# A change to a kernel

A Trainium2 kernel in Tile for eight cores. Each change is traced through the code before it is run; then its result is given, and at the end why.

## The inputs

From the reference program:

~~~python
D_MODEL = 2048
BATCH = 1
SEQ = 256
DEPTH = 1
HEAD_DIM = 64
N_HEADS_TOTAL = D_MODEL // HEAD_DIM
MIX_WIDTH = N_HEADS_TOTAL * HEAD_DIM
N_NSA_HEADS = N_HEADS_TOTAL // 2
N_FOX_HEADS = N_HEADS_TOTAL - N_NSA_HEADS
NSA_GQA = 4
N_NSA_KV = N_NSA_HEADS // NSA_GQA
CMP_BLOCK = 32
CMP_STRIDE = 16
CMP_HIDDEN = 2 * HEAD_DIM
SLC_BLOCK = 64
SLC_TOP_N = 16
WINDOW = 512
Q_BLOCK = 128
SLC_Q_BLOCK = 64
REL_BUCKETS = 32
REL_MAX_DIST = 128
N_GROUPS = 4
EXPERTS_PER_GROUP = 8
N_EXPERTS = N_GROUPS * EXPERTS_PER_GROUP
EXPERT_TOP_K = 2
EXPERT_FF = D_MODEL // 4
NORM_EPS = 1e-6
NEG_INF = -1e30
FORCE_BONUS = 1e4
NSA_Q_COLS = N_NSA_HEADS * HEAD_DIM
NSA_KV_COLS = N_NSA_KV * HEAD_DIM
NSA_GATE_COLS = N_NSA_HEADS * 3
FOX_COLS = N_FOX_HEADS * HEAD_DIM
IN_SPLIT_SIZES = (NSA_Q_COLS,) + (NSA_KV_COLS,) * 6 + (NSA_GATE_COLS, FOX_COLS, FOX_COLS, FOX_COLS, N_FOX_HEADS)
IN_COLS = sum(IN_SPLIT_SIZES)
kernel_name = 'hybrid_nsa_fox_hmoe'
~~~

The reference program's inputs, by name, type and shape, before any split over the cores:

~~~text
x: bfloat16 [1, 256, 2048]
attn_norm_w: bfloat16 [1, 2048]
w_in: bfloat16 [1, 2048, 5696]
cmp_pe_k: bfloat16 [1, 32, 64]
cmp_pe_v: bfloat16 [1, 32, 64]
cmp_k_w1: bfloat16 [1, 2048, 128]
cmp_k_w2: bfloat16 [1, 128, 64]
cmp_v_w1: bfloat16 [1, 2048, 128]
cmp_v_w2: bfloat16 [1, 128, 64]
rel_bias_table: bfloat16 [32, 16]
fox_forget_b: bfloat16 [1, 16]
nsa_out_norm_w: bfloat16 [1, 1024]
fox_out_norm_w: bfloat16 [1, 1024]
w_out: bfloat16 [1, 2048, 2048]
ffn_norm_w: bfloat16 [1, 2048]
router_group_w: bfloat16 [1, 2048, 4]
router_group_b: bfloat16 [1, 4]
router_expert_w: bfloat16 [1, 2048, 32]
router_expert_b: bfloat16 [1, 32]
expert_w_gate: bfloat16 [1, 32, 2048, 512]
expert_w_up: bfloat16 [1, 32, 2048, 512]
expert_w_down: bfloat16 [1, 32, 512, 2048]
final_norm_w: bfloat16 [2048]
~~~

## The kernel

This version passes the check below. Parts that the changes do not touch are left out, as marked.

~~~python
import ml_dtypes
import numpy as np
import concourse.bass as bass
from concourse import mybir
from concourse.libnrt import PhysicalAddress, get_dma_mask_from_physical, logical_to_physical_core_id
AF = mybir.ActivationFunctionType
ALU = mybir.AluOpType
AX = mybir.AxisListType
f32 = mybir.dt.float32
bf = mybir.dt.bfloat16
f16 = mybir.dt.float16
u16 = mybir.dt.uint16
u32 = mybir.dt.uint32
i32 = mybir.dt.int32
CORES = ("core_a", "core_b", "hbm")
GROUPS = [list(range(8))]
EPS = 1e-6
NEG = -1e30
BUCKET_START = [0, 1, 2, 3, 4, 5, 6, 7, 8, 9, 10, 11, 12, 13, 14, 15, 16, 19, 21, 24, 27, 31, 35, 40, 46, 52, 59, 67, 77, 87, 99, 113]
CAP = 64
def input_shard_spec():
    return {
        "w_out": (None, None, CORES),
        "router_group_w": (None, CORES, None),
        "router_expert_w": (None, CORES, None),
        "expert_w_gate": (None, CORES, None, None),
        "expert_w_up": (None, CORES, None, None),
        "expert_w_down": (None, CORES, None, None),
    }
def bucket_onehot():
    t = np.zeros((33, 512), np.float32)
    for k in range(512):
        d = 255 - k
        b = 32 if d < 0 else max(i for i, s in enumerate(BUCKET_START) if d >= s)
        t[b, k] = 1.0
    return t.astype(ml_dtypes.bfloat16)
def kernel(tc, ins, outs, dump=None):
# ... lines 38 to 41 left out
    V, A, P, T, SP = nc.vector, nc.scalar, nc.gpsimd, nc.tensor, nc.sync
    win = ins["w_in"][0].rearrange("(k p) n -> p k n", p=128)
    xin = ins["x"][0].rearrange("(b p) d -> p b d", p=128)
    KB = 1024
    SLOT = 16 * KB
    LATE = 4 * SLOT
    sync_dep = mybir.DependencyInfo(mybir.DependencyClass.Sync, mybir.DependencyReason.DATA)
    order_dep = mybir.DependencyInfo(mybir.DependencyClass.NoSync, mybir.DependencyReason.DATA)
    class Paced:
        def __init__(self, depth, after=()):
            self.depth, self.sent, self.after = depth, [], after
        def __call__(self, out, in_):
            d = SP.dma_start(out=out, in_=in_)
            n = len(self.sent)
            for a in ([self.sent[-1]] if n else [p.sent[-1] for p in self.after]):
                tc.add_manual_dep(d.ins, a.ins.name, order_dep, reason="bulk load order")
            for a in ([self.sent[-self.depth]] if n >= self.depth else [p.sent[n - self.depth] for p in self.after]):
                tc.add_manual_dep(d.ins, a.ins.name, sync_dep, reason="bulk load pacing")
            self.sent.append(d)
            return d
    def wview(name, e):
        return ins[name][0, e].rearrange("(k p) n -> p k n", p=128)
    with tc.sbuf_pool(name="big", bufs=1) as big, tc.sbuf_pool(name="keep", bufs=1) as kp, \
            tc.sbuf_pool(name="work", bufs=2) as wk, tc.psum_pool(name="ps", bufs=2) as ps:
        def bank(tag, bufs, dtype=f32, cols=None):
            cols = cols or (512 if dtype == f32 else 1024)
            return ps.tile([128, cols], dtype, tag=tag, bufs=bufs, name=tag)
        ones = kp.tile([128, 128], f32, name="ones")
        V.memset(ones[:], 1.0)
        idf = kp.tile([128, 128], f32, name="idf")
        P.affine_select(out=idf[:], in_=ones[:], pattern=[[1, 128]], compare_op=ALU.is_equal, fill=0.0, base=0, channel_multiplier=-1)
        idb = kp.tile([128, 128], bf, name="idb")
        V.tensor_copy(idb[:], idf[:])
        tab = kp.tile([33, 16], bf, name="tab")
        V.memset(tab[32:33, :], NEG)
        A.dma_start(out=tab[0:32, :], in_=ins["rel_bias_table"][:, :])
        oh = kp.tile([33, 512], bf, name="oh")
        A.dma_start(out=oh[:], in_=nc.inline_tensor(bucket_onehot(), name="bucket_onehot")[:, :])
        pe = kp.tile([16, 2, 128], bf, name="pe")
        P.dma_start(out=pe[:, 0, :], in_=ins["cmp_pe_k"][0].rearrange("(k l) d -> k (l d)", l=2))
        P.dma_start(out=pe[:, 1, :], in_=ins["cmp_pe_v"][0].rearrange("(k l) d -> k (l d)", l=2))
        w2k = kp.tile([128, 2, 64], bf, name="w2k")
        w2v = kp.tile([128, 64], bf, name="w2v")
# ... lines 85 to 87 left out
        vrow = kp.tile([32, 128], bf, name="vrow")
        A.dma_start(out=vrow[0:16, :], in_=ins["attn_norm_w"][0].rearrange("(r c) -> r c", c=128))
        A.dma_start(out=vrow[16:32, :], in_=ins["ffn_norm_w"][0].rearrange("(r c) -> r c", c=128))
        arena = big.tile([128, 5 * SLOT // 2], bf, name="arena", offset=LATE)
        def late(shape, dtype, off):
            n = int(np.prod(shape[1:])) * mybir.dt.size(dtype) // 2
            v = arena[0:shape[0], off // 2:off // 2 + n]
            if dtype != bf:
                v = v.bitcast(dtype)
            if len(shape) == 3:
                v = v.rearrange("p (a b) -> p a b", a=shape[1])
            elif len(shape) == 4:
                v = v.rearrange("p (a b c) -> p a b c", a=shape[1], b=shape[2])
            return v
# ... lines 102 to 105 left out
        tab4 = kp.tile([33, 4], bf, name="tab4")
        V.tensor_copy(tab4[:], tab[:, bass.ds(grp * 4, 4)])
        fps = bank("m", 2)
        T.matmul(fps[0:4, :], tab4[:], oh[:], start=True, stop=True)
        frow = kp.tile([4, 512], bf, name="frow")
        V.tensor_copy(frow[:], fps[0:4, :])
        scr = nc.dram_tensor("bias_rows", [4, 512], bf)
# ... lines 113 to 115 left out
        vT = kp.tile([128, 32], f32, name="vT")
        V.tensor_copy(vT[:], vps[:, 0:32])
        ss = kp.tile([128, 2, 2], f32, name="ss")
# ... lines 119 to 135 left out
        epst = kp.tile([128, 1], f32, name="epst")
        V.memset(epst[:], EPS)
        nhalf = kp.tile([128, 8], f32, name="nhalf")
        P.memset(nhalf[:], -0.5)
        def rsqrt_mean(out, ss, n, w):
            V.tensor_scalar(out=out, in0=ss, scalar1=1.0 / n, scalar2=EPS, op0=ALU.mult, op1=ALU.add)
            parts = out.shape[0]
            P.tensor_tensor(out=out, in0=out, in1=nhalf[0:parts, 0:w], op=ALU.pow)
        rstd = kp.tile([128, 2], f32, name="rstd")
        V.tensor_reduce(out=rstd[:], in_=ss[:], axis=AX.X, op=ALU.add)
        rsqrt_mean(rstd[:], rstd[:], 2048, 2)
        diag = late([128, 2, 128], f32, 20 * KB)
        rps = bank("m", 2)
        for b in range(2):
            V.tensor_scalar(out=diag[:, b, :], in0=idf[:], scalar1=rstd[:, b:b + 1], scalar2=None, op0=ALU.mult)
            T.matmul(rps[:, b * 128:(b + 1) * 128], ones[:], diag[:, b, :], start=True, stop=True)
        rbc = kp.tile([128, 256], f32, name="rbc")
        V.tensor_copy(rbc[:], rps[:, 0:256])
        rbcb = kp.tile([128, 256], bf, name="rbcb")
        V.memset(rbcb[:], 0.0)
        rbq = kp.tile([128, 256], f32, name="rbq")
        V.tensor_scalar(out=rbq[:], in0=rbc[:], scalar1=0.125, scalar2=None, op0=ALU.mult)
        pay1a = kp.tile([128, 260], f16, name="pay1a")
        pay1b = kp.tile([128, 260], f16, name="pay1b")
        wout = late([128, 16, 256], bf, 63 * KB)
        def slot(i):
            return late([128, 16, 512], bf, (i - 4) * SLOT) if i >= 4 else big.tile([128, 16, 512], bf, name=f"slot{i}", offset=i * SLOT)
        wg, wu = zip(*[(slot(2 * e), slot(2 * e + 1)) for e in range(4)])
        wdp = [late([128, 16, 512], bf, 4 * SLOT)] + [big.tile([128, 16, w], bf, name=f"wd{n}", offset=o) for n, w, o in (
# ... lines 165 to 179 left out
        EARLY = 32
        def proj_T(pst, lhs):
            for k in range(16):
                T.matmul(pst[:, 0:256], lhs(k), xT[:, k, :], start=k == 0, stop=k == 15)
        def proj_tok(pst, w, n, b):
            for k in range(16):
                T.matmul(pst[:, 0:n], xT[:, k, b * 128:(b + 1) * 128], w[:, k, 0:n], start=k == 0, stop=k == 15)
        def load_rest(paced):
            paced(wout[:], ins["w_out"][0].rearrange("(k p) n -> p k n", p=128))
            for o, i in stream[:EARLY]:
                paced(o, i)
        def load_more(paced):
            for o, i in stream[EARLY:EARLY + 8]:
                paced(o, i)
            arm_last.append(paced)
        arm_last = []
        def exp_rows(S, pr, su):
            nm = wk.tile([128, 2], f32, name="nm", bufs=4)
            V.tensor_reduce(out=nm[:, 1:2], in_=S[:, 0:256], axis=AX.X, op=ALU.max, negate=True)
            V.tensor_reduce(out=nm[:, 0:1], in_=S[:, 256:384], axis=AX.X, op=ALU.max, negate=True)
            A.activation(out=pr[:, 0:256], in_=S[:, 0:256], func=AF.Exp, bias=nm[:, 1:2], accum_out=su[:, 1:2])
            A.activation(out=pr[:, 256:384], in_=S[:, 256:384], func=AF.Exp, bias=nm[:, 0:1], accum_out=su[:, 0:1])
        def scaled_transpose(pr, gs, i, on_dve):
            dg = wk.tile([128, 2, 128], f16, name="dg", bufs=4)
            for b in range(2):
                V.tensor_scalar(out=dg[:, b, :], in0=idh[:], scalar1=gs[:, b:b + 1], scalar2=None, op0=ALU.mult)
            pt = bank("pt", 2)
            T.matmul(pt[:, 0:128], pr[:, 256:384], dg[:, 0, :], start=True, stop=True)
            T.matmul(pt[:, 128:256], pr[:, 0:128], dg[:, 1, :], start=True, stop=True)
            T.matmul(pt[:, 256:384], pr[:, 128:256], dg[:, 1, :], start=True, stop=True)
            pts = late([128, 384], f16, 40 * KB + 768 * i)
            if on_dve:
# ... lines 212 to 215 left out
        def pv_T(O, j, hh, v0, v1, pts, start, stop):
            rows = slice(64 * hh, 64 * hh + 64)
            T.matmul(O[rows, j * 256:(j + 1) * 256], v0, pts[:, 0:256], start=start, stop=False)
            T.matmul(O[rows, j * 256 + 128:(j + 1) * 256], v1, pts[:, 256:384], start=False, stop=stop)
        def finish_heads(O, nw, j):
            pay, sq = (pay1a, pay1b)[j], late([128, 256], f32, (20 + j) * KB)
            A.activation(out=sq[:], in_=O[:, j * 256:(j + 1) * 256], func=AF.Square)
            V.tensor_scalar(out=pay[:, 0:256], in0=O[:, j * 256:(j + 1) * 256], scalar1=nw[:, j:j + 1], scalar2=None, op0=ALU.mult)
            sps = bank("m", 2)
            for b in range(2):
                T.matmul(sps[:, b:b + 1], sq[:, b * 128:(b + 1) * 128], ones[:, 0:1], start=True, stop=True)
            V.tensor_copy(pay[:, 256:260].bitcast(f32), sps[:, 0:2])
        def warm(n, after=None):
            wp = bank("m", 2)
            for i in range(n):
                m = T.matmul(wp[:, 0:256], idb[:], rbcb[:], start=True, stop=True)
                if after is not None and i == 0:
                    tc.add_manual_dep(m.ins, after.ins.name, sync_dep, reason="warm up")
        idh = kp.tile([128, 128], f16, name="idh")
        V.tensor_copy(idh[:], idf[:])
        def compress_hidden(w, w1, i):
# ... lines 237 to 239 left out
            kkT = wk.tile([128, 256], f16, name=f"kkT{i}", bufs=1)
# ... lines 241 to 245 left out
            peT = wk.tile([128, 16], bf, name=f"peT{i}", bufs=1)
# ... lines 247 to 254 left out
            hs = wk.tile([128, 15], f32, name=f"hs{i}", bufs=1)
            A.activation(out=hs[:], in_=hps[:, 0:15], func=AF.Exp, scale=-1.0)
            V.tensor_scalar(out=hs[:], in0=hs[:], scalar1=1.0, scalar2=None, op0=ALU.add)
            V.reciprocal(hs[:], hs[:])
            hid = wk.tile([128, 15], f16, name=f"hid{i}", bufs=1)
            V.tensor_tensor(out=hid[:], in0=hs[:], in1=hps[:, 0:15], op=ALU.mult)
            yield hid
        O = bank("o", 1)
        UU = late([128, 384], bf, 57344)
        MM = late([128, 256], bf, 61184)
# ... lines 265 to 268 left out
        payv = kp.tile([16, 64], f16, name="payv")
        V.memset(payv[:], 0.0)
        pcT = kp.tile([16, 4, 256], f16, name="pcT")
        nwf = kp.tile([128, 2], f32, name="nwf")
        anti = wk.tile([128, 128], bf, name="anti", bufs=1)
        val = wk.tile([128, 1], f32, name="val", bufs=1)
        pc = wk.tile([128, 8, 16], f16, name="pc", bufs=1)
        ksw = [wk.tile([128, 256], f16, name=f"ksw{i}", bufs=1) for i in range(2)]
        su = wk.tile([128, 8, 2], f32, name="su", bufs=1)
        ig = wk.tile([128, 2, 12], f32, name="ig", bufs=1)
        gs = wk.tile([128, 4, 2, 2], f32, name="gs", bufs=1)
        sc = wk.tile([128, 8, 15], f32, name="sc", bufs=1)
        mc = wk.tile([128, 8], f32, name="mc", bufs=1)
        su2 = wk.tile([128, 4, 2], f32, name="su2", bufs=1)
        gs2 = wk.tile([128, 4, 2], f32, name="gs2", bufs=1)
# ... lines 284 to 287 left out
        def scores2(h):
            j, hh = h // 2, h % 2
            rows = slice(64 * hh, 64 * hh + 64)
            S = bank("s", 3)
            T.matmul(S[:, 0:384], nlb[:, h, :], UU[:], start=True, stop=False)
            T.matmul(S[:, 0:384], nlb[:, 8 + h, :], UU[:], start=False, stop=False)
            T.matmul(S[:, 128:256], nlb[:, 4 + h, :], UU[:, 0:128], start=False, stop=False)
            T.matmul(S[:, 128:256], nlb[:, 12 + h, :], UU[:, 0:128], start=False, stop=False)
            T.matmul(S[:, 128:384], idb[:], MM[:], start=False, stop=False)
            T.matmul(S[:, 0:256], qT2[rows, j, 128:256], kT2[rows, j, 0:256], start=False, stop=False)
            T.matmul(S[:, 256:384], qT2[rows, j, 0:128], kT2[rows, j, 0:128], start=False, stop=True)
            exp_rows(S, prs2[:, h, :], su2[:, h, :])
            V.tensor_scalar(out=gs2[:, h, :], in0=su2[:, h, :], scalar1=1e-30, scalar2=None, op0=ALU.max)
            V.reciprocal(gs2[:, h, :], gs2[:, h, :])
        def attend2(h):
            pts = scaled_transpose(prs2[:, h, :], gs2[:, h, :], h, h % 2 == 1)
            pv_T(O, h // 2, h % 2, vf[:, 0, h * 64:(h + 1) * 64], vf[:, 1, h * 64:(h + 1) * 64], pts, True, True)
        wv2 = late([128, 16, 260], bf, 40 * KB)
        with tc.If(role < 1) as cond:
            nw = wk.tile([128, 2], bf, name="nw", bufs=1)
# ... lines 308 to 315 left out
            TT = late([128, 4, 256], bf, 60 * KB)
# ... lines 317 to 329 left out
            bc = wk.tile([128, 8], bf, name="bc", bufs=1)
            V.memset(bc[:], NEG)
            P.affine_select(out=val[:], in_=ones[:, 0:1], pattern=[[0, 1]], compare_op=ALU.is_ge, fill=0.0, base=-31, channel_multiplier=1)
            kcz = wk.tile([128, 2, 15], f16, name="kcz", bufs=1)
# ... lines 334 to 346 left out
            def scores(i):
                h, br = i // 2, i % 2
                j, hh = h // 2, h % 2
                rows = slice(64 * hh, 64 * hh + 64)
                kT = ksw[(hh + br) % 2]
                S = bank("s", 3)
                T.matmul(S[:, 0:256], anti[:], TT[:, h, :], start=True, stop=False)
                T.matmul(S[:, 256:384], anti[:], TT[:, h, 128:256], start=False, stop=False)
                T.matmul(S[:, 0:256], qT[rows, j, 128:256], kT[rows, 0:256], start=False, stop=False)
                T.matmul(S[:, 256:384], qT[rows, j, 0:128], kT[rows, 0:128], start=False, stop=True)
                exp_rows(S, prs[:, i, :], su[:, i, :])
            gl = wk.tile([128, 2, 12], f32, name="gl", bufs=1)
# ... lines 359 to 362 left out
            A.activation(out=ig[:], in_=gl[:], func=AF.Exp, scale=-1.0)
            V.tensor_scalar(out=ig[:], in0=ig[:], scalar1=1.0, scalar2=None, op0=ALU.add)
            gv = ig[:].rearrange("p b (h r) -> p h r b", r=3)
            def norms(h):
                g = gs[:, h]
                V.tensor_scalar(out=g, in0=su[:, 2 * h:2 * h + 2], scalar1=1e-30, scalar2=None, op0=ALU.max)
                V.tensor_tensor(out=g, in0=g, in1=gv[:, h, 1:3, :], op=ALU.mult)
                V.reciprocal(g, g)
            def turn(i):
                pts[i] = scaled_transpose(prs[:, i, :], gs[:, i // 2, i % 2, :], i, i % 4 == 3)
# ... lines 373 to 382 left out
            cps = bank("m", 2)
            T.matmul(cps[:, 0:15], w2k[:].rearrange("p a b -> p (a b)"), hid[:], start=True, stop=True)
            for hh in range(2):
                V.tensor_copy(kcz[64 * hh:64 * hh + 64, hh, :], cps[64 * hh:64 * hh + 64, 0:15])
# ... lines 387 to 394 left out
            for hh in range(2):
                for j in range(2):
                    h = 2 * j + hh
                    sl = scv[:, hh, j]
                    T.matmul(sl[:, 1, 0:14], anti[:], TT[:, h, 31:31 + 16 * 14].rearrange("p (c s) -> p c s", s=16)[:, :, 0], start=True, stop=False)
                    T.matmul(sl[:, 1, 14:15], anti[:], TT[:, h, 255:256], start=False, stop=False)
                    T.matmul(sl[:, 1, 0:15], qT[:, j, 128:256], kcz[:, hh, :], start=False, stop=True)
                    T.matmul(sl[:, 0, 0:6], anti[:], TT[:, h, 159:159 + 16 * 6].rearrange("p (c s) -> p c s", s=16)[:, :, 0], start=True, stop=False)
                    T.matmul(sl[:, 0, 6:7], anti[:], TT[:, h, 255:256], start=False, stop=False)
                    T.matmul(sl[:, 0, 7:15], idb[:], bc[:], start=False, stop=False)
                    T.matmul(sl[:, 0, 0:15], qT[:, j, 0:128], kcz[:, hh, :], start=False, stop=True)
            turn(2)
            scores(5)
# ... lines 408 to 412 left out
        with cond.Else():
            nw2 = wk.tile([128, 2], bf, name="nw2", bufs=1)
            SP.dma_start(out=nw2[:], in_=ins["fox_out_norm_w"][0, bass.ds(grp * 256, 256)].rearrange("(j p) -> p j", p=128))
            fbb = wk.tile([128, 4], bf, name="fbb", bufs=1)
# ... lines 417 to 444 left out
            z = wk.tile([128, 2, 4], f32, name="z", bufs=1)
            for b in range(2):
                pst = bank("pt", 2)
                for k in range(16):
                    T.matmul(pst[:, 0:4], xT[:, k, b * 128:(b + 1) * 128], wv2[:, k, 256:260], start=k == 0, stop=k == 15)
                V.scalar_tensor_tensor(out=z[:, b, :], in0=pst[:, 0:4], scalar=rstd[:, b:b + 1], in1=fbb[:], op0=ALU.mult, op1=ALU.add)
            comp = compress_hidden(wvc, w1v, 1)
            az = wk.tile([128, 2, 4], f32, name="az", bufs=1)
# ... lines 453 to 455 left out
            V.tensor_scalar(out=z[:], in0=z[:], scalar1=-1.0, scalar2=0.0, op0=ALU.mult, op1=ALU.max)
            V.tensor_tensor(out=z[:], in0=z[:], in1=az[:], op=ALU.add)
            nl = wk.tile([128, 2, 2, 4], bf, name="nl", bufs=1)
            V.tensor_copy(nl[:, 0, :, :], z[:])
# ... lines 460 to 465 left out
            cps = bank("m", 2)
            T.matmul(cps[0:15, 0:64], hid[:], w2v[:], start=True, stop=True)
            V.tensor_copy(payv[0:15, :], cps[0:15, 0:64])
        io = kp.tile([128, CAP], f32, name="io")
        P.iota(io[:], pattern=[[1, CAP]], base=0, channel_multiplier=0, allow_small_or_imprecise_dtypes=True)
        iof = kp.tile([128, 32], f32, name="iof")
        P.iota(iof[:], pattern=[[1, 32]], base=0, channel_multiplier=0, allow_small_or_imprecise_dtypes=True)
        iog = kp.tile([128, 32], f32, name="iog")
        P.iota(iog[:], pattern=[[1, 4], [0, 8]], base=0, channel_multiplier=0, allow_small_or_imprecise_dtypes=True)
        iol = kp.tile([128, 4], f32, name="iol")
        V.tensor_copy(iol[:], iof[:, bass.ds(pid * 4, 4)])
        us = kp.tile([128, 128], f32, name="us")
        P.affine_select(out=us[:], in_=ones[:], pattern=[[1, 128]], compare_op=ALU.is_gt, fill=0.0, base=0, channel_multiplier=-1)
        usb = kp.tile([128, 128], bf, name="usb")
        V.tensor_copy(usb[:], us[:])
        oneb = kp.tile([128, 128], bf, name="oneb")
        V.memset(oneb[:], 1.0)
        LG = kp.tile([128, 2, 8], f32, name="LG")
        V.memset(LG[:], NEG)
        g8 = kp.tile([128, 2, 8], f32, name="g8")
        gi = kp.tile([128, 2, 8], u32, name="gi")
        gif = kp.tile([128, 2], f32, name="gif")
        e8 = kp.tile([128, 2, 8], f32, name="e8")
        ei = kp.tile([128, 2, 8], u32, name="ei")
        eif = kp.tile([128, 2, 2], f32, name="eif")
        blk = kp.tile([128, 128], f32, name="blk")
        V.tensor_reduce(out=blk[:, 0:32], in_=idf[:].rearrange("q (j t) -> q t j", t=32), axis=AX.X, op=ALU.add)
        for j in range(1, 4):
            V.tensor_copy(blk[:, 32 * j:32 * j + 32], blk[:, 0:32])
        rest = Paced(4, arm_last)
        rv = kp.tile([16, 8, 64], f16, name="rv")
        with tc.collective(replica_groups=GROUPS, shared_outs=[rv[:]], sems=1) as cc:
            inc = cc.remote_dma_broadcast_einops(rv[:], payv[:], remote_sem=cc.sems[0], repeat="R p f -> S p R f")
            cc.wait_inc(cc.sems[0], inc, acquire=[rv[:]])
        with tc.If(role < 1) as cond:
            load_rest(lds[0])
            turn(3)
            scores(6)
            load_more(lds[0])
            V.tensor_reduce(out=mc[:], in_=sc[:], axis=AX.X, op=ALU.add)
            mcv = mc[:].rearrange("p (hh j b) -> p hh j b", hh=2, b=2)
            ic = ig[:].rearrange("p b (j hh r) -> p hh j b r", hh=2, r=3)
# ... lines 508 to 531 left out
            vc = wk.tile([16, 64], f16, name="vc", bufs=1)
            V.tensor_copy(vc[:], rv[:, bass.ds(grp * 2 + 1, 1), :].rearrange("p o d -> p (o d)"))
            for h in range(4):
                j, hh = h // 2, h % 2
                T.matmul(O[64 * hh:64 * hh + 64, j * 256:(j + 1) * 256], vc[:], pcT[:, h, :], start=False, stop=j == 1)
        with cond.Else():
            load_rest(lds[1])
            scores2(2)
# ... lines 540 to 550 left out
        def share(pairs, **kw):
            with tc.collective(replica_groups=GROUPS, shared_outs=[d for d, _ in pairs], sems=len(pairs)) as cc:
                incs = [cc.remote_dma_broadcast_einops(d, x, remote_sem=q, repeat="R p f -> S p R f") for (d, x), q in zip(pairs, cc.sems)]
                for (d, _), q, inc in zip(pairs, cc.sems, incs):
                    cc.wait_inc(q, inc, acquire=[d])
        r1a = late([128, 8, 260], f16, 71 * KB)
        r1b = late([128, 8, 260], f16, 71 * KB + 4160)
        share([(r1a[:].bitcast(u16), pay1a[:].bitcast(u16)), (r1b[:].bitcast(u16), pay1b[:].bitcast(u16))])
        warm(8)
        xsl = kp.tile([128, 2, 256], bf, name="xsl")
        P.dma_start(out=xsl[:], in_=xin[:, :, bass.ds(pid * 256, 256)])
        fns = kp.tile([128, 2], bf, name="fns")
        P.dma_start(out=fns[:], in_=ins["ffn_norm_w"][0, bass.ds(pid * 256, 256)].rearrange("(j p) -> p j", p=128))
        fnf = kp.tile([128, 2], f32, name="fnf")
        V.tensor_copy(fnf[:], fns[:])
        wrb = kp.tile([128, 2, 36], bf, name="wrb")
        P.dma_start(out=wrb[:, :, 0:4], in_=ins["router_group_w"][0].rearrange("(c p) n -> p c n", p=128))
        P.dma_start(out=wrb[:, :, 4:36], in_=ins["router_expert_w"][0].rearrange("(c p) n -> p c n", p=128))
        wrf = kp.tile([128, 2, 36], f32, name="wrf")
        V.tensor_copy(wrf[:], wrb[:])
        rbias = kp.tile([128, 36], bf, name="rbias")
# ... lines 572 to 575 left out
        st = kp.tile([128, 2, 2], f32, name="st")
        sta = kp.tile([128, 2, 2], f32, name="sta")
        for t, r in ((sta, r1a), (st, r1b)):
            V.tensor_reduce(out=t[:], in_=r[:, :, 256:260].bitcast(f32).rearrange("p (g r) b -> p r b g", r=2), axis=AX.X, op=ALU.add)
        V.tensor_tensor(out=st[:], in0=st[:], in1=sta[:], op=ALU.add)
        stf = st[:].rearrange("p r b -> p (r b)")
        rsqrt_mean(stf, stf, 1024, 4)
        hsl = kp.tile([128, 2, 256], f32, name="hsl")
        pay2 = kp.tile([128, 512], bf, name="pay2")
        plog = kp.tile([128, 2, 40], f32, name="plog")
        V.memset(plog[:], 0.0)
        hwT = kp.tile([128, 2, 256], f32, name="hwT")
# ... lines 588 to 592 left out
                        ch = (R + j) if r == 0 else (R + 7 + j)
                        T.matmul(hps2[b][:, r * 256:(r + 1) * 256], r1[:, R, b * 128:b * 128 + 128], wout[:, ch, :],
                                 start=j == 0 and r == 0 and n == 0, stop=j == 1 and r == 1 and n == 3)
        for b in range(2):
            hp = hps2[b]
            V.scalar_tensor_tensor(out=hsl[:, b, :], in0=hp[:, 0:256], scalar=st[:, 0, b:b + 1], in1=xsl[:, b, :], op0=ALU.mult, op1=ALU.add)
            V.scalar_tensor_tensor(out=hsl[:, b, :], in0=hp[:, 256:512], scalar=st[:, 1, b:b + 1], in1=hsl[:, b, :], op0=ALU.mult, op1=ALU.add)
            htp = bank("pt", 2)
            for c in range(2):
                T.transpose(htp[:, c * 128:(c + 1) * 128], hsl[:, b, c * 128:(c + 1) * 128], idf[:])
            jk = wk.tile([128, 256], bf, name="jk")
            A.activation(out=jk[:], in_=hsl[:, b, :], func=AF.Square, accum_out=plog[:, b, 36:37])
            V.tensor_scalar(out=hwT[:, 0, b * 128:(b + 1) * 128], in0=htp[:, 0:128], scalar1=fnf[:, 0:1], scalar2=None, op0=ALU.mult)
            A.activation(out=hwT[:, 1, b * 128:(b + 1) * 128], in_=htp[:, 128:256], func=AF.Copy, scale=fnf[:, 1:2])
            lps = bank("m", 2)
            for c in range(2):
                T.matmul(lps[:, 0:36], hwT[:, c, b * 128:(b + 1) * 128], wrf[:, c, :], start=c == 0, stop=c == 1)
            last_log = V.tensor_copy(plog[:, b, 0:36], lps[:, 0:36])
        V.tensor_copy(pay2[:], hsl[:].rearrange("p b c -> p (b c)"))
        for o, i in stream[63:]:
            rest(o, i)
        rl = kp.tile([128, 8, 80], f32, name="rl")
        r2 = kp.tile([128, 8, 512], bf, name="r2")
        share([(rl[:], plog[:].rearrange("p b f -> p (b f)")), (r2[:], pay2[:])])
        def off_path(d):
            tc.add_manual_dep(d.ins, last_log.ins.name, order_dep, reason="router logits first")
        s16 = kp.tile([128, 16], f32, name="s16")
        V.tensor_reduce(out=s16[:], in_=idf[:].rearrange("q (r p) -> q p r", p=16), axis=AX.X, op=ALU.add)
        selr = kp.tile([128, 2, 32], bf, name="selr")
        selh = kp.tile([128, 2, 32], bf, name="selh")
        off_path(V.memset(selr[:], 0.0))
        idpad = kp.tile([128, 384], bf, name="idpad")
        off_path(V.memset(idpad[:], 0.0))
        V.tensor_copy(idpad[:, 128:256], idb[:])
        for b in range(2):
            V.tensor_copy(selr[:, b, 16 * b:16 * b + 16], s16[:])
            V.tensor_copy(selh[:, b, :], idpad[:, bass.ds(pid * 32 + (128 - 128 * b), 32)])
        tot = kp.tile([128, 2, 40], f32, name="tot")
        tsum = V.tensor_reduce(out=tot[:].rearrange("p b f -> p (b f)"), in_=rl[:].rearrange("p r f -> p f r"), axis=AX.X, op=ALU.add)
        warm(16, tsum)
        rs2 = kp.tile([128, 2], f32, name="rs2")
        rsqrt_mean(rs2[:], tot[:, :, 36], 2048, 2)
        EL = kp.tile([128, 2, 32], f32, name="EL")
        for b in range(2):
            V.scalar_tensor_tensor(out=LG[:, b, 0:4], in0=tot[:, b, 0:4], scalar=rs2[:, b:b + 1], in1=rbias[:, 0:4], op0=ALU.mult, op1=ALU.add)
        for b in range(2):
            V.max(out=g8[:, b, :], in_=LG[:, b, :])
        for b in range(2):
            V.max_index(out=gi[:, b, :], in_max=g8[:, b, :], in_values=LG[:, b, :])
        V.tensor_copy(gif[:], gi[:, :, 0])
        for b in range(2):
            V.scalar_tensor_tensor(out=EL[:, b, :], in0=tot[:, b, 4:36], scalar=rs2[:, b:b + 1], in1=rbias[:, 4:36], op0=ALU.mult, op1=ALU.add)
        EM = kp.tile([128, 2, 32], f32, name="EM")
        for b in range(2):
            V.tensor_scalar(out=EM[:, b, :], in0=iog[:], scalar1=gif[:, b:b + 1], scalar2=NEG, op0=ALU.not_equal, op1=ALU.mult)
        V.tensor_tensor(out=EM[:], in0=EM[:], in1=EL[:], op=ALU.add)
        for b in range(2):
            V.max(out=e8[:, b, :], in_=EM[:, b, :])
        for b in range(2):
            V.max_index(out=ei[:, b, :], in_max=e8[:, b, :], in_values=EM[:, b, :])
        V.tensor_copy(eif[:], ei[:, :, 0:2])
        sel1 = kp.tile([128, 2, 4], f32, name="sel1")
        sel = kp.tile([128, 2, 4], bf, name="sel")
        for b in range(2):
            V.tensor_scalar(out=sel1[:, b, :], in0=iol[:], scalar1=eif[:, b, 0:1], scalar2=None, op0=ALU.is_equal)
            V.scalar_tensor_tensor(out=sel[:, b, :], in0=iol[:], scalar=eif[:, b, 1:2], in1=sel1[:, b, :], op0=ALU.is_equal, op1=ALU.add)
        pps = bank("m", 2)
        T.matmul(pps[:, 0:4], usb[:], sel[:, 0, :], start=True, stop=True)
        T.matmul(pps[:, 4:8], oneb[:], sel[:, 0, :], start=True, stop=False)
        T.matmul(pps[:, 4:8], usb[:], sel[:, 1, :], start=False, stop=True)
        pos = kp.tile([128, 2, 4], f32, name="pos")
        V.tensor_scalar(out=sel1[:], in0=sel[:], scalar1=-1000.0, scalar2=1000.0, op0=ALU.mult, op1=ALU.add)
        V.tensor_tensor(out=pos[:], in0=pps[:, 0:8].rearrange("p (b e) -> p b e", b=2), in1=sel1[:], op=ALU.add)
        def gather(pos):
            for b in range(2):
                V.tensor_tensor(out=G[:, b, :, :], in0=io[:].unsqueeze(1).to_broadcast([128, 4, CAP]), in1=pos[:, b, :].unsqueeze(2).to_broadcast([128, 4, CAP]), op=ALU.is_equal)
                V.tensor_scalar(out=Gr[:, b, :, :], in0=G[:, b, :, :], scalar1=rs2[:, b:b + 1], scalar2=None, op0=ALU.mult)
        def gather_mm(gp, k2):
            for i in range(2):
                for b in range(2):
                    t = T.matmul(gp[:, i * 256:(i + 1) * 256], r2[:, k2, b * 256 + i * 128: b * 256 + i * 128 + 128], Gr[:, b, :, :].rearrange("p e s -> p (e s)"), start=b == 0, stop=b == 1)
            return t
        def combine():
            for b in range(2):
                P.tensor_tensor(out=Gc[:, b, :, :], in0=G[:, b, :, :], in1=cwl[:, b, :].unsqueeze(2).to_broadcast([128, 4, CAP]), op=ALU.mult)
            gtp = bank("m", 2, bf)
            for pr in range(2):
                for b in range(2):
                    t = T.transpose(gtp[:, pr * 256 + b * 128: pr * 256 + b * 128 + 128], Gc[:, b, 2 * pr:2 * pr + 2, :].rearrange("p e s -> p (e s)"), idb[:])
                    tc.add_manual_dep(t.ins, xg_last.ins.name, order_dep, reason="gather first")
            for pr in range(2):
                V.tensor_copy(GT[:, pr, :].rearrange("q (b s p) -> q b s p", b=2, p=16), gtp[:, pr * 256:pr * 256 + 256].rearrange("q (s b p) -> q b s p", b=2, p=16))
        def hidden(e, g, u):
            gu = bank("s", 3)
            for half, w in enumerate((g, u)):
                for f in range(4):
                    c = (half * 4 + f) * CAP
                    for k in range(16):
                        T.matmul(gu[:, c:c + CAP], w[:, k, f * 128:(f + 1) * 128], xg[:, k, e * CAP:(e + 1) * CAP], start=k == 0, stop=k == 15)
            sg = wk.tile([128, 4 * CAP], f32, name="sg")
            A.activation(out=sg[:], in_=gu[:, 0:4 * CAP], func=AF.Silu)
            V.tensor_tensor(out=he[:, e, :, :].rearrange("p f s -> p (f s)"), in0=sg[:], in1=gu[:, 4 * CAP:8 * CAP], op=ALU.mult)
            return sg
        G = kp.tile([128, 2, 4, CAP], bf, name="G")
        Gr = kp.tile([128, 2, 4, CAP], f16, name="Gr")
        Gc = kp.tile([128, 2, 4, CAP], bf, name="Gc")
        gather(pos)
        xg = kp.tile([128, 16, 256], bf, name="xg")
        for k2 in range(8):
            gp = bank("s", 3)
            xg_last = gather_mm(gp, k2)
            for i in range(2):
                k = 2 * k2 + i
                if i == 0:
                    V.tensor_scalar(out=xg[:, k, :], in0=gp[:, 0:256], scalar1=vT[:, 16 + k:17 + k], scalar2=None, op0=ALU.mult)
                else:
                    A.activation(out=xg[:, k, :], in_=gp[:, 256:512], func=AF.Copy, scale=vT[:, 16 + k:17 + k])
        ge = kp.tile([128, 2, 4], f32, name="ge")
        V.tensor_tensor(out=ge[:], in0=LG[:, :, 0:4], in1=g8[:, :, 0:1].to_broadcast([128, 2, 4]), op=ALU.subtract)
        A.activation(out=ge[:], in_=ge[:], func=AF.Exp)
        pg = kp.tile([128, 2], f32, name="pg")
        V.tensor_reduce(out=pg[:], in_=ge[:], axis=AX.X, op=ALU.add)
        wt = kp.tile([128, 2, 2], f32, name="wt")
        V.tensor_tensor(out=wt[:, :, 1], in0=e8[:, :, 1], in1=e8[:, :, 0], op=ALU.subtract)
        A.activation(out=wt[:, :, 1], in_=wt[:, :, 1], func=AF.Exp)
        V.scalar_tensor_tensor(out=wt[:, :, 0], in0=wt[:, :, 1], scalar=1.0, in1=pg[:], op0=ALU.add, op1=ALU.mult)
        V.reciprocal(wt[:, :, 0], wt[:, :, 0])
        V.tensor_tensor(out=wt[:, :, 1], in0=wt[:, :, 1], in1=wt[:, :, 0], op=ALU.mult)
        cwl = kp.tile([128, 2, 4], f32, name="cwl")
        for b in range(2):
            V.tensor_scalar(out=sel1[:, b, :], in0=iol[:], scalar1=eif[:, b, 1:2], scalar2=wt[:, b, 1:2], op0=ALU.is_equal, op1=ALU.mult)
            V.tensor_scalar(out=cwl[:, b, :], in0=iol[:], scalar1=eif[:, b, 0:1], scalar2=wt[:, b, 0:1], op0=ALU.is_equal, op1=ALU.mult)
        V.tensor_tensor(out=cwl[:], in0=cwl[:], in1=sel1[:], op=ALU.add)
        GT = kp.tile([128, 2, 256], bf, name="GT")
        combine()
        sel32 = kp.tile([128, 2, 32], f32, name="sel32")
        hot = kp.tile([128, 2, 32], bf, name="hot")
        for b in range(2):
            V.tensor_scalar(out=sel32[:, b, :], in0=iof[:], scalar1=eif[:, b, 0:1], scalar2=None, op0=ALU.is_equal)
            V.scalar_tensor_tensor(out=hot[:, b, :], in0=iof[:], scalar=eif[:, b, 1:2], in1=sel32[:, b, :], op0=ALU.is_equal, op1=ALU.add)
        cps = bank("m", 2)
        for b in range(2):
            t = T.matmul(cps[:, 0:32], oneb[:], hot[:, b, :], start=b == 0, stop=b == 1)
            tc.add_manual_dep(t.ins, xg_last.ins.name, order_dep, reason="gather first")
        longest = kp.tile([128, 1], f32, name="longest")
        V.tensor_reduce(out=longest[:], in_=cps[:, 0:32], axis=AX.X, op=ALU.max)
        longi = kp.tile([128, 1], i32, name="longi")
        V.tensor_copy(longi[:], longest[:])
        he = kp.tile([128, 4, 4, CAP], bf, name="he")
        for e in range(4):
            sg = hidden(e, wg[e], wu[e])
        pre = wk.tile([128, 1], f32, name="pre", bufs=1)
        A.activation(out=pre[:], in_=sg[:, 0:1], func=AF.Square)
        A.activation(out=pre[:], in_=pre[:], func=AF.Sqrt)
        send = big.tile([128, 2, 2048], bf, name="send", offset=3 * SLOT)
        fwb = big.tile([128, 512], bf, name="fwb", offset=3 * SLOT + 8 * KB)
        for j in range(4):
            P.dma_start(out=fwb[32 * j:32 * j + 32, :], in_=ins["final_norm_w"][j * 512:(j + 1) * 512].unsqueeze(0).to_broadcast([32, 512]))
        pieces = [(0, 0, 512), (1, 0, 512), (2, 0, 512), (3, 0, 256), (3, 256, 256)]
        zps = [bank("o", 1), bank("s", 3)]
        zss = kp.tile([128, 2], f32, name="zss")
        jk2 = wk.tile([128, 256], bf, name="jk2", bufs=1)
        zw = big.tile([128, 512], f32, name="zw", offset=5 * SLOT)
        allo = [big.tile([128, 8, 256], bf, name=f"allo{i}", offset=5 * SLOT + (4 + 4 * i) * KB) for i in range(2)]
        for t in allo:
            P.memset(t[:], 0.0)
        zsp = bank("m", 2)
        parts = [(0, 4, 0, 1792), (4, 5, 1792, 256)]
        r3 = [big.tile([128, 2, w], bf, name=f"r3_{n}", offset=4 * SLOT + n * 8 * KB) for n, (_, _, _, w) in enumerate(parts)]
        def zsum(q):
            p0, p1, first, w = parts[q]
            for half in range(2):
                for j, c0, cw in pieces[p0:p1]:
                    if c0 <= 256 * half < c0 + cw:
                        o = j * 512 + 256 * half - first
                        for b in range(2):
                            rows = slice(32 * j, 32 * j + 32)
                            T.matmul(zps[half][rows, 0:256], selr[:, b, :], r3[q][:, b, o:o + 256], start=False, stop=b == 1, tile_position=(0, 32 * j))
        def zsquare(half):
            c = slice(256 * half, 256 * half + 256)
            A.activation(out=jk2[:], in_=zps[half][:, 0:256], func=AF.Square, accum_out=zss[:, half:half + 1])
            V.tensor_tensor(out=zw[:, c], in0=zps[half][:, 0:256], in1=fwb[:, c], op=ALU.mult)
            T.matmul(zsp[:, 0:1], blk[:], zss[:, half:half + 1], start=half == 0, stop=half == 1)
        with tc.collective(replica_groups=GROUPS, shared_outs=[r[:] for r in r3], sems=2) as cc:
            incs = []
            for n, (j, c0, cw) in enumerate(pieces):
                ysb = []
                for pr in range(2):
                    yp = bank("pt", 2)
                    for ee in range(2):
                        e = 2 * pr + ee
                        for f in range(4):
                            last = T.matmul(yp[64 * ee:64 * ee + 64, 0:cw], he[:, e, f, :], wdp[n][:, e * 4 + f, :], start=f == 0, stop=f == 3)
                    y1 = wk.tile([128, 512], bf, name="y1", bufs=3)
                    (V.tensor_copy if pr else A.copy)(y1[:, 0:cw], yp[:, 0:cw])
                    ysb.append(y1)
                sl = slice(j * 512 + c0, j * 512 + c0 + cw)
                for b in range(2):
                    op = bank("m", 2)
                    for pr in range(2):
                        T.matmul(op[:, 0:cw], GT[:, pr, b * 128:(b + 1) * 128], ysb[pr][:, 0:cw], start=pr == 0, stop=pr == 1)
                    if b == 0:
                        V.tensor_copy(send[:, b, sl], op[:, 0:cw])
                    else:
                        A.copy(send[:, b, sl], op[:, 0:cw])
                if n == 0:
                    for k in range(8):
                        for b in range(2):
                            j2 = k // 2
                            t = T.matmul(zps[k % 2][32 * j2:32 * j2 + 32, 0:256], selh[:, b, :], r2[:, k, b * 256:(b + 1) * 256], start=b == 0, stop=False, tile_position=(0, 32 * j2))
                            tc.add_manual_dep(t.ins, last.ins.name, order_dep, reason="off the gather's way")
                for q, (_, p1, first, w) in enumerate(parts):
                    if n == p1 - 1:
                        incs.append(cc.remote_dma_broadcast_einops(r3[q][:], send[:, :, first:first + w], remote_sem=cc.sems[q], rearrange="R (S p) b f -> S (R p) b f"))
            cc.wait_inc(cc.sems[0], incs[0], acquire=[r3[0][:]])
            zsum(0)
            zsquare(0)
            cc.wait_inc(cc.sems[1], incs[1], acquire=[r3[1][:]])
            zsum(1)
            zsquare(1)
        zr = kp.tile([128, 1], f32, name="zr")
        A.activation(out=zr[:], in_=zsp[:, 0:1], func=AF.Sqrt, scale=1.0 / 2048, bias=epst[:])
        V.reciprocal(zr[:], zr[:])
        fin = big.tile([128, 512], bf, name="fin", offset=5 * SLOT + 2 * KB)
        for i in range(2):
            V.tensor_scalar(out=fin[:, i * 256:(i + 1) * 256], in0=zw[:, i * 256:(i + 1) * 256], scalar1=zr[:], scalar2=None, op0=ALU.mult)
        with tc.collective(replica_groups=GROUPS, shared_outs=[t[:] for t in allo], sems=2) as cc:
            for arm in tc.SwitchCoreId([mybir.EngineType.Pool]):
                phys = [logical_to_physical_core_id(arm.logical // 8 * 8 + r, arm.node_id_4) for r in range(8)]
                masks = [get_dma_mask_from_physical(p, phys[0]) for p in phys]
                me = arm.logical % 8
                to = PhysicalAddress.from_phys(phys[0], node_id=arm.node_id_4)
                for i in range(2):
                    cc.remote_dma(allo[i][:, me, :], fin[:, i * 256:(i + 1) * 256], remote_sem=cc.sems[i], pid=to.pnc, routing_id=to.rid, dma_engine_mask=masks[me])
                if me == 0:
                    for i in range(2):
                        cc.wait_inc(cc.sems[i], sum(m.bit_count() for m in masks), acquire=[allo[i][:]])
        ov = outs[0][0].rearrange("(r t) (j i f) -> i j t r f", t=32, j=4, f=256)
        stores = []
        for i in range(2):
            for j in range(4):
                stores.append((SP if j % 2 == 0 else A).dma_start(out=ov[i, j], in_=allo[i][32 * j:32 * j + 32, :, :]))
        zsv = big.tile([128, 512], f32, name="zsv", offset=7 * SLOT + 8 * KB)
        for half in range(2):
            V.tensor_copy(zsv[:, half * 256:half * 256 + 256], zps[half][:, 0:256])
        xw = [big.tile([128, 16, 512], bf, name=f"xw{i}", offset=i * SLOT) for i in range(2)]
        xd = big.tile([128, 4, 2048], bf, name="xd", offset=2 * SLOT)
        xsend = big.tile([128, 2, 2048], bf, name="xsend", offset=3 * SLOT)
        xy = big.tile([128, 2, 2048], bf, name="xy", offset=4 * SLOT)
        xacc = big.tile([128, 2, 2048], f32, name="xacc", offset=6 * SLOT)
        xr3 = big.tile([128, 2, 2048], bf, name="xr3", offset=7 * SLOT)
        xz = big.tile([128, 512], f32, name="xz", offset=7 * SLOT + 10 * KB)
        xjk = big.tile([128, 512], f32, name="xjk", offset=7 * SLOT + 12 * KB)
        xfin = big.tile([128, 512], bf, name="xfin", offset=7 * SLOT + 14 * KB)
        xall = big.tile([128, 8, 512], bf, name="xall", offset=8 * SLOT)
        posr = kp.tile([128, 2, 4], f32, name="posr")
        need = nc.values_load(longi[0:1, 0:1], min_val=0, max_val=256)
        with tc.If(need > CAP):
            V.memset(xacc[:], 0.0)
            for rnd in range(1, 256 // CAP):
                V.tensor_scalar(out=posr[:], in0=pos[:], scalar1=-float(rnd * CAP), scalar2=None, op0=ALU.add)
                gather(posr)
                for k2 in range(8):
                    gp = bank("s", 3)
                    gather_mm(gp, k2)
                    for i in range(2):
                        k = 2 * k2 + i
                        V.tensor_scalar(out=xg[:, k, :], in0=gp[:, i * 256:(i + 1) * 256], scalar1=vT[:, 16 + k:17 + k], scalar2=None, op0=ALU.mult)
                combine()
                for e in range(4):
                    SP.dma_start(out=xw[0][:], in_=wview("expert_w_gate", e))
                    SP.dma_start(out=xw[1][:], in_=wview("expert_w_up", e))
                    SP.dma_start(out=xd[:], in_=wdv[:, 4 * e:4 * e + 4, :])
                    hidden(e, xw[0], xw[1])
                    for j in range(4):
                        yp = bank("pt", 2)
                        rows = slice(64 * (e % 2), 64 * (e % 2) + 64)
                        for f in range(4):
                            T.matmul(yp[rows, :], he[:, e, f, :], xd[:, f, j * 512:(j + 1) * 512], start=f == 0, stop=f == 3)
                        V.tensor_copy(xy[rows, e // 2, j * 512:(j + 1) * 512], yp[rows, :])
                for j in range(4):
                    sl = slice(j * 512, j * 512 + 512)
                    for b in range(2):
                        op = bank("m", 2)
                        for pr in range(2):
                            T.matmul(op[:, 0:512], GT[:, pr, b * 128:(b + 1) * 128], xy[:, pr, sl], start=pr == 0, stop=pr == 1)
                        V.tensor_tensor(out=xacc[:, b, sl], in0=op[:, 0:512], in1=xacc[:, b, sl], op=ALU.add)
            V.tensor_copy(xsend[:], xacc[:])
            with tc.collective(replica_groups=GROUPS, shared_outs=[xr3[:]], sems=1) as cc:
                inc = cc.remote_dma_broadcast_einops(xr3[:], xsend[:], remote_sem=cc.sems[0], rearrange="R (S p) b f -> S (R p) b f")
                cc.wait_inc(cc.sems[0], inc, acquire=[xr3[:]])
            xzp = bank("s", 3)
            for j in range(4):
                for b in range(2):
                    T.matmul(xzp[32 * j:32 * j + 32, :], selr[:, b, :], xr3[:, b, j * 512:(j + 1) * 512], start=b == 0, stop=b == 1, tile_position=(0, 32 * j))
            V.tensor_tensor(out=xz[:], in0=xzp[:], in1=zsv[:], op=ALU.add)
            A.activation(out=xjk[:], in_=xz[:], func=AF.Square, accum_out=zss[:, 0:1])
            xsp = bank("m", 2)
            T.matmul(xsp[:, 0:1], blk[:], zss[:, 0:1], start=True, stop=True)
            A.activation(out=zr[:], in_=xsp[:, 0:1], func=AF.Sqrt, scale=1.0 / 2048, bias=epst[:])
            V.reciprocal(zr[:], zr[:])
            V.tensor_tensor(out=xz[:], in0=xz[:], in1=fwb[:], op=ALU.mult)
            V.tensor_scalar(out=xfin[:], in0=xz[:], scalar1=zr[:], scalar2=None, op0=ALU.mult)
            share([(xall[:], xfin[:])])
            ov2 = outs[0][0].rearrange("(r t) (j f) -> j t r f", t=32, f=512)
            for j in range(4):
                d = SP.dma_start(out=ov2[j], in_=xall[32 * j:32 * j + 32, :, :])
                for st_ in stores:
                    tc.add_manual_dep(d.ins, st_.ins.name, sync_dep, reason="after the first output")
~~~

## The check

Each version is built for the chip and then run in the instruction-level simulator with its race detector on. The run must end, and the outputs must be finite and agree with the reference within bounds. A version can fail by a data race, a semaphore race, a deadlock, NaN or inf, wrong values, a read of memory that it has not written, or a refusal by the build. The simulator fills memory that was never written with NaN and refuses most reads of bytes that still belong to an earlier tile. Tile gives a tile its slot at its first write; tiles of one tag take their slots in the order in which the code first writes them, while other ready work may be reordered; a deadlock over slots is found when the kernel is built.

## Change 1, to the kernel above

~~~diff
--- before.py
+++ after.py
@@ -693,6 +693,7 @@
             A.activation(out=sg[:], in_=gu[:, 0:4 * CAP], func=AF.Silu)
             V.tensor_tensor(out=he[:, e, :, :].rearrange("p f s -> p (f s)"), in0=sg[:], in1=gu[:, 4 * CAP:8 * CAP], op=ALU.mult)
             return sg
+        V.tensor_scalar(out=pos[:], in0=pos[:], scalar1=float(CAP - 8), scalar2=None, op0=ALU.add)
         G = kp.tile([128, 2, 4, CAP], bf, name="G")
         Gr = kp.tile([128, 2, 4, CAP], f16, name="Gr")
         Gc = kp.tile([128, 2, 4, CAP], bf, name="Gc")
@@ -847,7 +848,7 @@
         xall = big.tile([128, 8, 512], bf, name="xall", offset=8 * SLOT)
         posr = kp.tile([128, 2, 4], f32, name="posr")
         need = nc.values_load(longi[0:1, 0:1], min_val=0, max_val=256)
-        with tc.If(need > CAP):
+        with tc.If(need > 8):
             V.memset(xacc[:], 0.0)
             for rnd in range(1, 256 // CAP):
                 V.tensor_scalar(out=posr[:], in0=pos[:], scalar1=-float(rnd * CAP), scalar2=None, op0=ALU.add)
~~~

### Trace

1. The diff has two hunks.
 - Hunk 1 adds one VectorE `tensor_scalar` that adds `float(CAP - 8)` = 56.0 in place to `pos` (f32, [128,2,4], SBUF), just before `G` and `gather(pos)`.
 - Hunk 2 lowers the guard of the last block from `need > CAP` to `need > 8`. No tile, pool tag, bank or semaphore is declared or resized.

2. Hunk 1, legality and order. Input and output are the same f32 SBUF bytes, at the same addresses and step. The writer is `V.tensor_tensor(out=pos[:], in0=pps..., in1=sel1[:]...)`, which fills all 8 columns. The Trainium skill warns that VectorE's drain does not make a same-engine read-after-write safe; here the dependency goes through tile `pos`, whose semaphores Tile generates. The readers, `gather(pos)` and the `posr` line, both follow in code. `sel1` is rewritten only later, for `cwl`.

3. Hunk 1, values. A chosen token has sel 1, so `sel1` = -1000+1000 = 0 and pos = rank. An unchosen token has 1000 plus its prefix count. After the add these become rank+56 and at least 1056. In the first gather `io` holds 0..63: rank 0 matches slot 56, rank 7 slot 63, rank 8 (64) nothing. Slots 0..55 match no token, so their `Gr` columns are zero. The matmuls write zeros to `xg`, Silu gives 0, and `GT` rows for them are 0. Everything is written and finite.

4. Are the dropped ranks picked up? `posr` = pos - 64*rnd.
 - rnd 1: rank - 8, slots 0..63 take ranks 8..71; ranks 0..7 are -8..-1 and match nothing.
 - rnd 2: ranks 72..135.
 - rnd 3, the last: ranks 136..199.
 - Unchosen tokens stay at 864 or more.
 Ranks 200..255 have no round. That needs one expert chosen by over 200 of 256 tokens, against a mean of 512/32 = 16. The printed lines show no such skew.

5. Is the block entered, and by every core? `longest` is the maximum of 32 counts that sum to 512, so it is at least 16 > 8: taken always. The counts come from `hot` over all 32 experts, derived from `rl`, which each core receives in the same R order. `need` is thus equal on all cores, and no core misses the collectives inside the block.

6. Does the block overwrite live bytes? In 16 KiB slots: `xw` takes 0 and 1, `xd` 2, `xsend` the first 8 KiB of 3, `xy` 8 KiB of 4, `xacc` all of 6, `xr3` 8 KiB of 7, `xall` 8 KiB of 8. `fwb` begins at 3*SLOT+8 KiB, right after `xsend`. `zsv` occupies slot 7 from 8 to 10 KiB, `xz` 10 to 12, `xjk` 12 to 14, `xfin` 14 to 15. `allo` is in slot 5, untouched. `G`, `xg`, `GT`, `r2`, `cwl` and `he` are in `kp`. The live operands survive.

7. Does each read have a writer? `xacc` is memset. For e = 0..3, `xy[rows, e // 2]` fills both 64-row halves of both pairs before the `GT` matmuls. `xsend` is a full copy; `xr3` is acquired by `wait_inc`. `xzp` is written in four quadrants, j = 0..3, each with its own start; the Trainium skill says `first_mm` clears only the written quadrants, so they do not disturb each other. `zsv` was copied from `zps` before any new "s" bank is needed.

8. Is the sum right? `zps` holds the residual from `selh` plus ranks 0..7. `zsv` keeps it, column j*512+256*half at row 32j. `xr3` through `selr` adds the remaining ranks in the same token order, since `combine()` reuses the `(s b p)` permutation. Square, `blk`, Sqrt and reciprocal recompute the norm on the full `xz`; only then is `fwb` multiplied in. `xacc` is f32 and `xsend` bf16, as fine as `send`.

9. Which output remains? The first stores now hold incomplete values. Each `ov2` store has a `sync_dep` on all eight `stores`, on SP and ACT alike, so the full result lands last. `xall` holds all eight cores' rows, 32 tokens by 2048 columns each.

10. `wdv` and parts of the weight layout are in left-out lines. Forecast: a pass, with most assignments moved to the second block. The riskiest new access is the second write of the output, closed by `tc.add_manual_dep(d.ins, st_.ins.name, sync_dep, ...)`; the residual doubt is the remote traffic of the block now executed.

Verdict before the run: it passes the check (chance of passing: 86 in 100).

### Result

The version failed with a semaphore race.

~~~text
concourse.bass_interp.WorkerRaceCondition: Worker process crashed during simulation: 1 (exit code 1), 2 (exit code 1), 3 (exit code 1), 4 (exit code 1), 5 (exit code 1), 6 (exit code 1), 7 (exit code 1), 8 (exit code 1)
Worker 1 raised bass_rust.SemaphoreRace: Pool (I-2313) waits for semaphore $255 monotonic_255 >= 80, which can be met by core 3 (I-2302) (incremented it to 66), core 0 (I-2302) (incremented it to 68), core 1 (I-2302) (incremented it to 70), core 5 (I-2302) (incremented it to 72), core 7 (I-2302) (incremented it to 74), core 2 (I-2302) (incremented it to 76), core 4 (I-2302) (incremented it to 78), core 6 (I-2302) (incremented it to 80) and also by core 4 (I-2302) (incremented it to 78), core 6 (I-2302) (incremented it to 80), core 7 (I-5711) (incremented it to 82), core 5 (I-5711) (incremented [cut]
(The other workers' errors are in this exception's `raised`, and on stderr.)
~~~

## Why change 1 failed

Another version passed the same check. Against the failing version:

~~~diff
--- before.py
+++ after.py
@@ -817,7 +817,7 @@
         fin = big.tile([128, 512], bf, name="fin", offset=5 * SLOT + 2 * KB)
         for i in range(2):
             V.tensor_scalar(out=fin[:, i * 256:(i + 1) * 256], in0=zw[:, i * 256:(i + 1) * 256], scalar1=zr[:], scalar2=None, op0=ALU.mult)
-        with tc.collective(replica_groups=GROUPS, shared_outs=[t[:] for t in allo], sems=2) as cc:
+        with tc.collective(replica_groups=GROUPS, shared_outs=[t[:] for t in allo], sems=2, alternate_barrier_sems=True) as cc:
             for arm in tc.SwitchCoreId([mybir.EngineType.Pool]):
                 phys = [logical_to_physical_core_id(arm.logical // 8 * 8 + r, arm.node_id_4) for r in range(8)]
                 masks = [get_dma_mask_from_physical(p, phys[0]) for p in phys]
~~~

The message shows one Pool wait, for `$255 >= 80`, that two sets of increments can meet. One is I-2302 from all eight cores (up to 80). The other mixes I-2302 from cores 4 and 6 with I-5711 from cores 7 and 5 (82 onward); the rest of the list is cut off.

Each core adds 2, so one collective adds 16, and 80 is the fifth: `rv`, the first two `share` calls, `r3`, then `allo`. I-5711, which counts on from 80, is then the ready signal of the sixth, `xr3`, inside `with tc.If(need > 8)`. `allo` is a gather. Every core sends to `phys[0]`, and only `if me == 0:` declares arrivals. A core other than 0 therefore gets nothing that proves its peers passed their wait. It can signal the sixth collective while a peer still waits for 80.

The deciding rule comes from the message: a wait must not be meetable by an increment that is ordered neither after the wait nor after the increments that the wait counts. In the kernel before change 1 `need > CAP` was presumably false, so the sixth signal never came.

`alternate_barrier_sems=True` on the `allo` collective, by its name, puts neighbouring ready counts on different semaphores, which removes the overlap itself.

If, as Pool order suggests, core 7 signals again only after its own 80, all eight were already ready, so an early release would do no damage (not run). The detector reports it all the same, because nothing orders that increment after the peer's wait or after the increments that this wait counts.

On a chip. Only the checker objects to this; by the code and the pages no harm to the result on a chip follows (not run).

The trace in hindsight. Step 5 tested only that every core enters the block: "no core misses the collectives inside the block". It assumed that matching participation makes back-to-back collectives safe. No step compared the `allo` collective with the one that now follows it. Step 10 named "the remote traffic of the block now executed" as a residual doubt but did not follow it.

The printed code shows the difference. The other collectives declare, with `wait_inc`, data from all eight cores, which each peer sends only when it is past its own ready wait. The declaration itself holds no engine; this core's later accesses to the acquired buffer wait for that data. The `allo` collective sends only to `phys[0]` and has its `wait_inc` under `if me == 0:`. Lowering the guard places `xr3` directly after that gather for the first time, since step 5 itself found the guard always true.

The arithmetic of steps 3, 4 and 6 recounts correctly. Step 10's choice of the second output write as the riskiest access was wrong.

To carry over. When a change makes a collective run directly after a gather to one core, check what orders the next ready signals after the peers' ready waits, or after the increments that those waits count; a core that receives nothing in the gather has no such proof.
